# A change to a kernel

A Trainium2 kernel in Tile. Each change is traced through the code before it is run; then its result is given, and at the end why.

## The inputs

From the reference program:

~~~python
D_MODEL = 1024
BATCH = 1
SEQ = 512
DEPTH = 1
CHUNK = 64
D_BRANCH = D_MODEL // 2
D_CONV = D_BRANCH
CONV_WIDTH = 3
D_RWKV = D_BRANCH
RWKV_HEAD_DIM = 64
RWKV_HEADS = D_RWKV // RWKV_HEAD_DIM
DECAY_LORA = 64
AICL_LORA = 64
GATE_LORA = 128
MEM_LEN = 256
MEM_HEADS = 4
D_MEM = D_BRANCH
MEM_HEAD_DIM = D_MEM // MEM_HEADS
N_BRANCH = 3
D_IN_PROJ = 3 * D_CONV + 3 * D_RWKV + D_MEM
N_GROUPS = 8
EXPERTS_PER_GROUP = 8
N_EXPERTS = N_GROUPS * EXPERTS_PER_GROUP
TOP_K = 2
D_EXPERT = 512
ROUTE_BLOCK = 128
NORM_EPS = 1e-6
GN_EPS = 64e-5
kernel_name = "hybrid_conv_rwkv7_memxattn_hmoe_block"
~~~

The reference program's inputs, by name, type and shape:

~~~text
x: float32 [1, 512, 1024]
mem: float32 [1, 256, 1024]
g_mix: float32 [1, 1024]
g_mem: float32 [1, 1024]
w_in: float32 [1, 1024, 3584]
conv_w: float32 [1, 512, 3]
mu_rkv: float32 [1, 3, 512]
mu_wag: float32 [1, 3, 1024]
w_lora1: float32 [1, 1024, 64]
w_lora2: float32 [1, 64, 512]
w0: float32 [1, 512]
a_lora1: float32 [1, 1024, 64]
a_lora2: float32 [1, 64, 512]
a0: float32 [1, 512]
g_lora1: float32 [1, 1024, 128]
g_lora2: float32 [1, 128, 512]
k_k: float32 [1, 512]
k_a: float32 [1, 512]
r_k: float32 [1, 8, 64]
ln_x_w: float32 [1, 512]
ln_x_b: float32 [1, 512]
w_kv_mem: float32 [1, 1024, 1024]
w_branch: float32 [1, 3, 512, 1024]
w_gate: float32 [1, 1024, 3072]
b_gate: float32 [1, 3072]
w_o: float32 [1, 1024, 1024]
g_ffn: float32 [1, 1024]
w_router_group: float32 [1, 1024, 8]
b_router_group: float32 [1, 8]
w_router_expert: float32 [1, 1024, 64]
b_router_expert: float32 [1, 64]
w_exp_gate: float32 [1, 64, 1024, 512]
w_exp_up: float32 [1, 64, 1024, 512]
w_exp_down: float32 [1, 64, 512, 1024]
g_final: float32 [1024]
~~~

## The kernel

This version passes the check below. Parts that the changes do not touch are left out, as marked.

~~~python
from contextlib import ExitStack
from itertools import chain, islice
import concourse.bass as bass
import concourse.tile as tile
from concourse import mybir
from concourse._compat import with_exitstack
F32 = mybir.dt.float32
F32R = mybir.dt.float32r
I32 = mybir.dt.int32
U32 = mybir.dt.uint32
AF = mybir.ActivationFunctionType
OP = mybir.AluOpType
AX = mybir.AxisListType
BF = mybir.dt.bfloat16
PSUM = bass.MemoryType.PSUM
T, D, MEM = 512, 1024, 256
NT, ND = T // 128, D // 128
HD, C, NC = 64, 64, 8
DEC = 0.6065306597126334
EPS, GN_EPS = 1e-6, 64e-5
def _spans(widths):
    out, o = {}, 0
    for n, w in widths:
        out[n] = (o, o + w)
        o += w
    return out, o
_COLS = [("g_mix", 8), ("g_mem", 8), ("mu_wag", 24), ("conv_w", 12), ("mu_rkv", 12), ("w0", 4),
         ("a0", 4), ("k_k", 4), ("k_a", 4), ("r_k", 4), ("b_gate", 24), ("g_ffn", 8)]
PV, NPV = _spans(_COLS)
_CC = [("bones", 128), ("mask_e", 128), ("mask_o", 128), ("strict", 64), ("id2", 64)]
CC, NCC = _spans(_CC)
_RC = [("iota", 128), ("tri", 128), ("e64", 64), ("b16", 16)]
RC, NRC = _spans(_RC)
NG, NO = 32, 16
CAP = 64
EV, OD = slice(0, 64), slice(64, 128)
@with_exitstack
def block_kernel(ctx, tc, I, out, dbg=None):
    nc = tc.nc
    const = ctx.enter_context(tc.tile_pool(name="const", bufs=1))
    pv = const.tile([128, NPV], F32, name="pv")
    ident = const.tile([128, 128], F32, name="ident")
    sr = const.tile([128, 1], F32, name="sr")
    one = const.tile([128, 1], F32, name="one")
    nc.vector.memset(one, 1.0)
    nc.scalar.activation(sr, one, AF.Sqrt)
    def par(name, i=0, n=None):
        a, b = PV[name]
        return pv[:, a + i:(b if n is None else a + i + n)]
    def f(ap):
        return ap.bitcast(F32)
    cnt = [0]
    psum = ctx.enter_context(tc.tile_pool(name="psum", bufs=1, space=PSUM))
    pro = ctx.enter_context(ExitStack())
    keep = pro.enter_context(tc.tile_pool(name="keep", bufs=1))
    wpool = {"f": pro.enter_context(tc.tile_pool(name="wf", bufs=2))}
    def split(hi, lo, src):
        nc.scalar.activation(hi, src, AF.Copy)
        nc.vector.tensor_tensor(lo, src, f(hi), op=OP.subtract)
    def split_w(src, shape, tag="f"):
        n = 3 if tag == "f" else 2
        wh = wpool[tag].tile([128] + shape, F32R, name="wh", bufs=n)
        wl = wpool[tag].tile([128] + shape, F32R, name="wl", bufs=n)
        nc.scalar.activation(wh, src, AF.Copy)
        cnt[0] += 1
        eng = nc.gpsimd if cnt[0] % 3 else nc.vector
        eng.tensor_tensor(wl, src, f(wh), op=OP.subtract)
        return wh, wl
    def mm3(ps, wh, wl, xh, xl, nk, first=True, last=True, skip=False):
        for k in range(nk):
            for i, (w, x) in enumerate(((wh, xh), (wh, xl), (wl, xh))):
                nc.tensor.matmul(ps, w(k), x(k), start=first and k == 0 and i == 0,
                                 stop=last and k == nk - 1 and i == 2, skip_group_check=skip)
    def dense_t(ps, t, xh, xl, nk=8, tag="f", first=True, last=True, skip=False):
        for k0 in range(0, nk, 4):
            wh, wl = split_w(t[:, k0:k0 + 4], [4, 128], tag)
            mm3(ps, lambda k: wh[:, k], lambda k: wl[:, k], lambda k: xh(k0 + k), lambda k: xl(k0 + k), 4,
                first=first and k0 == 0, last=last and k0 + 4 == nk, skip=skip)
    def fetch(src, nk=8, tag="f"):
        ts = []
        for k0 in range(0, nk, 4):
            ts.append(wpool[tag].tile([128, 4, 128], F32, name="wsrc", bufs=4))
            nc.sync.dma_start(ts[-1], src[:, k0:k0 + 4])
        return ts
    def dense(ps, src, xh, xl, nk=8, tag="f", first=True, ts=None):
        for k0 in range(0, nk, 4):
            t = ts[k0 // 4] if ts else fetch(src[:, k0:k0 + 4], 4, tag)[0]
            dense_t(ps, t, lambda k: xh(k0 + k), lambda k: xl(k0 + k), 4, tag, first and k0 == 0, k0 + 4 == nk, not first)
    def acc_r(nm="pr", n=T):
        return psum.tile([128, n], F32, name=nm, bufs=2)
    z = [keep.tile([128, T], F32, name=f"z{m}") for m in range(ND)]
    keep2 = pro.enter_context(ExitStack())
    yk = keep2.enter_context(tc.tile_pool(name="yk", bufs=1))
    yr = [yk.tile([128, T], F32, name=f"yr{k}") for k in range(4)]
    hpool = pro.enter_context(ExitStack())
    wpool["r"] = hpool.enter_context(tc.tile_pool(name="wr", bufs=2))
    big = hpool.enter_context(tc.tile_pool(name="big", bufs=1))
    hh = big.tile([128, ND, T], F32R, name="hh")
    hl = big.tile([128, ND, T], F32R, name="hl")
    H1 = lambda k: hh[:, k]
    H2 = lambda k: hl[:, k]
    def rows(xs, src, *ts):
        for t in ts:
            nc.sync.dma_start(xs[:, t], src[t * 128:(t + 1) * 128])
    def norm_t(pool, xs, n, g, th, tl):
        ss = pool.tile([128, n], F32, name="ss")
        for t in range(n):
            junk = pool.tile([128, D], F32, name="junk")
# ... lines 109 to 112 left out
            nc.scalar.activation(s, s, AF.Sqrt)
            nc.vector.tensor_scalar(xs[:, t], xs[:, t], s, None, op0=OP.mult)
        nk = 4 // n
        for k0 in range(0, ND, nk):
            ps = psum.tile([128, nk, n, 128], F32, name="pr" if k0 // nk % 2 else "pt", bufs=2)
            for t in range(n):
                for k in range(nk):
                    nc.tensor.transpose(ps[:, k, t], xs[:, t, (k0 + k) * 128:(k0 + k + 1) * 128], ident)
            for k in range(k0, k0 + nk):
                pf = ps[:, k - k0].rearrange("p a b -> p (a b)")
                nc.scalar.activation(th[:, k], pf, AF.Copy, scale=par(g, k, 1))
                nc.vector.scalar_tensor_tensor(tl[:, k], pf, par(g, k, 1), f(th[:, k]), op0=OP.mult, op1=OP.subtract)
    rw = hpool.enter_context(tc.tile_pool(name="rw", bufs=1))
    cst = rw.tile([128, NCC], F32, name="cst")
    bones, mask_e, mask_o, strict, id2 = (cst[:, CC[n][0]:CC[n][1]] for n, _ in _CC)
    fil = hpool.enter_context(tc.tile_pool(name="fil", bufs=1))
    def kept(nm, o, n=4, dt=F32R):
        return [keep.tile([128, T], dt, name=f"{nm}{k}", tag=f"y{o + k}") for k in range(n)]
    ymh, yml = kept("ymh", 0), kept("yml", 4)
    with ExitStack() as attn:
        kv = attn.enter_context(tc.tile_pool(name="kv", bufs=1))
        km = kv.tile([128, 2, 4, MEM], F32R, name="km")
        vm = kv.tile([128, 2, 2, 512], F32R, name="vm")
        with tc.tile_pool(name="xin", bufs=1) as xin, tc.tile_pool(name="mem", bufs=1) as mp:
            mh = mp.tile([128, ND, MEM], F32R, name="mh")
            ml = mp.tile([128, ND, MEM], F32R, name="ml")
            xm = mp.tile([128, 2, D], F32, name="xm")
            xs = xin.tile([128, NT, D], F32, name="xs")
            rows(xm, I["mem"], 0)
            nc.scalar.dma_start(ident, I["ident"])
            rows(xm, I["mem"], 1)
            nc.scalar.dma_start(pv, I["pv"])
            wk = [fetch(I["w_k"][0], 8, "r")]
            rows(xs, I["x"], 0, 1)
# ... lines 147 to 149 left out
            for h in range(4):
                ps = acc_r("pr", MEM)
                dense(ps, I["w_k"][h], lambda k: mh[:, k], lambda k: ml[:, k], tag="r",
                      ts=wk[h] if h < 2 else None)
                split(km[:, 0, h], km[:, 1, h], ps)
            norm_t(xin, xs, NT, "g_mix", hh, hl)
            pvs = [psum.tile([128, T], F32, name=nm) for nm in ("pc", "pco")]
            for k in range(ND):
                wv = wpool["r"].tile([128, 512], F32, name="wv", tag="wsrc", bufs=4)
# ... lines 159 to 165 left out
            for m in range(2):
                split(vm[:, 0, m], vm[:, 1, m], pvs[m])
        at = attn.enter_context(tc.tile_pool(name="att", bufs=1))
        sc = 128.0 ** -0.5
        ah = at
        for h in range(4):
            q = ah.tile([128, 2, T], F32R, name="q", bufs=2)
            ps = acc_r("pr")
            dense(ps, I["w_in"][24 + h], H1, H2, tag="r")
            split(q[:, 0], q[:, 1], ps)
            P = ah.tile([128, NT, MEM], F32, name="P", bufs=2)
            st = ah.tile([128, 2, NT], F32, name="st", bufs=2)
            for t2 in range(2):
                ps = psum.tile([128, 2, MEM], F32, name="pt", bufs=2)
# ... lines 180 to 184 left out
                nc.vector.tensor_reduce(s[:, 0], ps, axis=AX.X, op=OP.max)
                nc.vector.tensor_scalar(s[:, 0], s[:, 0], -sc, None, op0=OP.mult)
                for i in range(2):
                    nc.scalar.activation(P[:, 2 * t2 + i], ps[:, i], AF.Exp, scale=sc, bias=s[:, 0, i:i + 1],
                                         accum_out=s[:, 1, i:i + 1])
                nc.vector.reciprocal(s[:, 1], s[:, 1])
                for i in range(2):
                    nc.vector.tensor_scalar(P[:, 2 * t2 + i], P[:, 2 * t2 + i], s[:, 1, i:i + 1], None, op0=OP.mult)
            PT = ah.tile([128, 2, 2, T], F32R, name="PT")
            for m in range(2):
                ps = acc_r("pr")
                for t in range(NT):
                    nc.tensor.transpose(ps[:, t * 128:(t + 1) * 128], P[:, t, m * 128:(m + 1) * 128], ident)
                split(PT[:, 0, m], PT[:, 1, m], ps)
            ps = acc_r("pr")
            hs = slice(h * 128, (h + 1) * 128)
            mm3(ps, lambda k: vm[:, 0, k, hs], lambda k: vm[:, 1, k, hs], lambda k: PT[:, 0, k], lambda k: PT[:, 1, k], 2)
            split(ymh[h], yml[h], ps)
    nc.scalar.dma_start(cst, I["cst"])
    tw = rw.tile([128, T], F32, name="tw")
    sgt = rw.tile([128, T], F32, name="sgt")
    w2 = rw.tile([128, 2, 512], F32, name="w2")
    nc.sync.dma_start(w2[0:64, 0], I["w_lora2"])
    nc.sync.dma_start(w2[64:128, 0], I["a_lora2"])
    nc.sync.dma_start(w2[:, 1], I["g_lora2"])
    with tc.tile_pool(name="lora", bufs=1) as lo:
        w1 = lo.tile([128, 8, 256], F32, name="w1")
        for nm, c0, n in (("w_lora1", 0, 64), ("a_lora1", 64, 64), ("g_lora1", 128, 128)):
            nc.sync.dma_start(w1[:, :, c0:c0 + n], I[nm].rearrange("(k p) c -> p k c", p=128))
        wq = lo.tile([128, 8, 256], F32, name="wq")
        mu = par("mu_wag").rearrange("p (i k) -> p i k", i=3)
        for i, (c0, n) in enumerate(((0, 64), (64, 64), (128, 128))):
            nc.vector.tensor_tensor(wq[:, :, c0:c0 + n], w1[:, :, c0:c0 + n],
                                    mu[:, i].unsqueeze(2).to_broadcast([128, 8, n]), op=OP.mult)
        nc.vector.tensor_tensor(w1, w1, wq, op=OP.subtract)
        for i in range(2):
            cs = slice(i * 128, (i + 1) * 128)
            ps = acc_r()
            dense_t(ps, wq[:, :, cs], H1, H2, tag="r")
            qs = lo.tile([128, 1 + T], F32, name="qs", bufs=2)
            nc.vector.memset(qs[:, 0:1], 0.0)
            nc.scalar.activation(qs[:, 1:], ps, AF.Copy)
            ps = acc_r()
            dense_t(ps, w1[:, :, cs], H1, H2, tag="r")
            if i == 0:
                nc.vector.tensor_tensor(tw, ps, qs[:, 0:T], op=OP.add)
                nc.scalar.activation(tw[0:64], tw[0:64], AF.Tanh)
            else:
                nc.vector.tensor_tensor(sgt, ps, qs[:, 0:T], op=OP.add)
                nc.scalar.activation(sgt, sgt, AF.Sigmoid)
    omu = rw.tile([128, 12], F32, name="omu")
    nc.vector.tensor_scalar(omu, par("mu_rkv"), -1.0, 1.0, op0=OP.mult, op1=OP.add)
    lnw = rw.tile([128, 4, HD], F32, name="lnw")
    lnb = rw.tile([128, 4, HD], F32, name="lnb")
    for nm, t in (("ln_x_w", lnw), ("ln_x_b", lnb)):
        v = I[nm].rearrange("o (q e j c) -> o q e j c", q=2, e=2, j=2)
        for e, rows in ((1, EV), (0, OD)):
            nc.scalar.dma_start(t[rows].rearrange("p (q j) c -> p q j c", q=2),
                                v[:, :, e].to_broadcast([64, 2, 2, HD]))
    def rwkv_pass(rp, ps_):
        AR = rp.tile([128, 2, NC, 4, C], F32, name="AR")
        E2 = rp.tile([128, 2, 2, NC, 128], F32, name="E2")
        U = rp.tile([128, 2, NC, C], F32, name="U", tag="uy")
        V = rp.tile([128, 2, 64 + T + 64], F32, name="V")
        bon = rp.tile([128, 2, NC], F32, name="bon")
        nc.vector.memset(V[:, :, 0:64], 0.0)
        nc.vector.memset(V[:, :, 64 + T:], 0.0)
        for j in range(2):
            p = 2 * ps_ + j
            def two(nm):
                t = rp.tile([128, 2, T], F32, name=nm, tag="b4", bufs=4)
                return t[:, 0], t[:, 1]
            r, kx = two("rk")
            for i, dst in ((1, kx), (0, r), (2, V[:, j, 64:64 + T])):
                ps = acc_r()
                dense(ps, I["w_in"][12 + 4 * i + p], H1, H2, tag="r")
                sh = rp.tile([128, 1 + T], F32, name="sh")
                nc.vector.memset(sh[:, 0:1], 0.0)
                nc.scalar.activation(sh[:, 1:], ps, AF.Copy, scale=par("mu_rkv", 4 * i + p, 1))
                nc.vector.scalar_tensor_tensor(dst, ps, omu[:, 4 * i + p:4 * i + p + 1], sh[:, 0:T],
                                               op0=OP.mult, op1=OP.add)
            sg, ai = two("sa")
            twh = rp.tile([128, 2, T], F32R, name="twh", tag="BK")
            split(twh[:, 0], twh[:, 1], tw)
            w2p = w2[:, 0].rearrange("p (q e j c) -> p q j e c", q=2, e=2, j=2)[:, ps_, j]
            wah, wal = split_w(w2p, [2, 64], "r")
            for rows, dst, b in ((EV, sg, "w0"), (OD, ai, "a0")):
                ps = acc_r()
                mm3(ps, lambda k: wah[rows].rearrange("p e c -> p (e c)"), lambda k: wal[rows].rearrange("p e c -> p (e c)"),
                    lambda k: twh[rows, 0], lambda k: twh[rows, 1], 1)
                nc.scalar.activation(dst, ps, AF.Sigmoid, bias=par(b, p, 1))
            cum, WI = two("cw")
            for c in range(NC):
                cs = slice(c * C, c * C + C)
                nc.vector.tensor_tensor_scan(cum[:, cs], one.to_broadcast([128, C]), sg[:, cs], 0.0, OP.mult, OP.add)
            nc.scalar.activation(WI, cum, AF.Exp, scale=-DEC)
            nc.vector.tensor_tensor(sg, cum, sg, op=OP.subtract)
            nc.scalar.activation(sg, sg, AF.Exp, scale=-DEC)
            nc.scalar.activation(cum, cum, AF.Exp, scale=DEC)
            WE, IW = sg, cum
            sq, kk = two("sk")
            nc.scalar.activation(sq, kx, AF.Square, scale=par("k_k", p, 1))
            ps = acc_r()
            nc.tensor.matmul(ps, bones, sq, start=True, stop=True)
            nc.vector.tensor_scalar(sq, ps, 1e-24, None, op0=OP.max)
            nc.vector.reciprocal(sq, sq)
            nc.scalar.activation(sq, sq, AF.Sqrt)
            nc.vector.scalar_tensor_tensor(kk, kx, par("k_k", p, 1), sq, op0=OP.mult, op1=OP.mult)
            nc.vector.tensor_scalar(sq, ai, 1.0, par("k_a", p, 1), op0=OP.subtract, op1=OP.mult)
            nc.vector.scalar_tensor_tensor(kx, sq, 1.0, kx, op0=OP.add, op1=OP.mult)
            nc.vector.tensor_tensor(ai, kk, ai, op=OP.mult)
            nc.vector.scalar_tensor_tensor(sq, r, par("r_k", p, 1), kx, op0=OP.mult, op1=OP.mult)
            pb = psum.tile([128, NC], F32, name="pr", bufs=2)
            for c in range(NC):
# ... lines 299 to 302 left out
            BK = rp.tile([128, NC, 2, C], F32, name="BK", tag="BK")
            def ch(t, rows):
                return t[rows].rearrange("p (c t) -> p c t", t=C)
            for rows, sa, sd, sr, sb, sk in ((EV, 0, 1, 2, 0, 1), (OD, 3, 2, 1, 1, 0)):
                nc.vector.scalar_tensor_tensor(AR[rows, j, :, sa], ch(kk, rows), -1.0, ch(WE, rows),
                                               op0=OP.mult, op1=OP.mult)
                nc.vector.tensor_tensor(BK[rows, :, sb], ch(ai, rows), ch(IW, rows), op=OP.mult)
                nc.vector.tensor_tensor(BK[rows, :, sk], ch(kx, rows), ch(IW, rows), op=OP.mult)
                nc.vector.tensor_tensor(AR[rows, j, :, sr], ch(r, rows), ch(WI, rows), op=OP.mult)
                nc.gpsimd.tensor_tensor(AR[rows, j, :, sd], id2[rows].unsqueeze(1).to_broadcast([64, NC, C]),
                                        ch(WI, rows)[:, :, C - 1:C].to_broadcast([64, NC, C]), op=OP.mult)
            for c2 in range(NC // 2):
                cc = slice(2 * c2, 2 * c2 + 2)
                pts = [psum.tile([128, 2, 256], F32, name="pt", bufs=2) for e in range(2)]
                for i in range(2):
                    c = 2 * c2 + i
                    for e, rows in ((0, EV), (1, OD)):
                        nc.tensor.matmul(pts[e][:, i, 0:192], BK[rows, c].rearrange("p s t -> p (s t)"),
                                         AR[rows, j, c, e:e + 3].rearrange("p s t -> p (s t)"),
                                         start=True, stop=True)
                for e, rows, krows, ca, cdr, sa, msk in ((0, EV, OD, 0, 64, 0, mask_e), (1, OD, EV, 128, 0, 3, mask_o)):
                    pt = pts[e]
                    nc.scalar.activation(U[rows, j, cc], pt[rows, :, ca:ca + 64], AF.Copy)
                    nc.vector.tensor_tensor(E2[:, j, e, cc], pt[:, :, cdr:cdr + 128],
                                            msk.unsqueeze(1).to_broadcast([128, 2, 128]), op=OP.mult)
                    nc.vector.tensor_tensor(AR[krows, j, cc, sa], pt[krows, :, ca:ca + 64],
                                            strict[krows].unsqueeze(1).to_broadcast([64, 2, C]), op=OP.mult)
        NB = 2 * NC
        Uf = U.rearrange("p j c t -> p (j c) t")
        Ub = rp.tile([128, 32, 32], F32, name="Ub", tag="b4", bufs=4)
        Xb = rp.tile([128, 32, 32], F32, name="Xb", tag="b4", bufs=4)
# ... lines 334 to 341 left out
        for s in range(31):
            n = 31 - s
            tmp = rp.tile([128, 256], F32, name="tmp")
# ... lines 345 to 348 left out
        X1 = rp.tile([128, 32, 32], F32, name="X1", tag="b4", bufs=4)
        XT = Ub
        Xt = rp.tile([128, NB, C], F32, name="Xt")
        nc.vector.transpose(XT.rearrange("p a b -> p (a b)"), Xb.rearrange("p a b -> p (a b)"))
        nc.vector.transpose(X1.rearrange("p a b -> p (a b)"), Xb.rearrange("p t k -> p k t"))
        for b in range(4):
            rows = slice(32 * b, 32 * b + 32)
            o = (b % 2) * 32
            nc.scalar.activation(Xt[rows, :, o:o + 32], XT[rows, :, 0:NB].rearrange("k t c -> k c t"), AF.Copy)
            if b % 2:
                nc.gpsimd.memset(Xt[rows, :, 0:32], 0.0)
        W2 = rp.tile([128, NB, 32], F32, name="W2", tag="b4", bufs=4)
        for e in range(2):
            r0, r1 = slice(64 * e, 64 * e + 32), slice(64 * e + 32, 64 * e + 64)
            pw = psum.tile([128, NB, 32], F32, name="pr", bufs=2)
            for c in range(NB):
                nc.tensor.matmul(pw[r1, c], Uf[r0, c, 32:64], X1[r0, :, c], start=True, stop=True)
            nc.scalar.activation(W2[r1], pw[r1], AF.Copy)
            pw = psum.tile([128, NB, 32], F32, name="pr", bufs=2)
            for c in range(NB):
                nc.tensor.matmul(pw[r0, c], W2[r1, c], Xt[r1, c, 32:64], start=True, stop=True)
            nc.scalar.activation(Xt[r0, :, 32:64], pw[r0], AF.Copy)
        Y = rp.tile([128, NC, 2, HD], F32, name="Y", tag="uy")
        bv = rp.tile([128, NC, 2, HD], F32, name="bv", tag="b4", bufs=4)
        RV = {}
        def window(w):
            pw = psum.tile([128, 2, 128], F32, name="pr", bufs=2)
            for j in range(2):
                nc.tensor.transpose(pw[:, j], V[:, j, 64 + w * C:64 + w * C + 128], ident)
            if w < NC - 1:
                RV[w + 1] = rp.tile([128, 2, 2, 2, HD], F32, name="RV", bufs=3)
                nc.scalar.activation(RV[w + 1][OD, :, 0], pw[OD, :, 0:64].unsqueeze(2).to_broadcast([64, 2, 2, HD]), AF.Copy)
            if w >= 0:
                nc.scalar.activation(RV[w][EV, :, 1], pw[EV, :, 64:128].unsqueeze(2).to_broadcast([64, 2, 2, HD]), AF.Copy)
                for rows, e in ((EV, 1), (OD, 0)):
                    nc.gpsimd.tensor_tensor(bv[rows, w], RV[w][rows, :, e, 0],
                                            bon[rows, :, w:w + 1].to_broadcast([64, 2, HD]), op=OP.mult)
        window(-1)
        window(0)
        for c in range(NC):
            R = RV[c]
            pch = psum.tile([128, 3, 2, 64], F32, name="pc")
            pco = psum.tile([128, 2, 64], F32, name="pco")
            RH = rp.tile([128, 2, HD], F32, name="RH")
            HE = ((0, EV, OD), (1, OD, EV))
            for e, rows, krows in HE:
                kr = slice(0, 128) if c else krows
                for j in range(2):
                    nc.tensor.matmul(pch[rows, 0, j], AR[kr, j, c, 3 * e], R[kr, j, e, 0], start=True, stop=True)
# ... lines 398 to 401 left out
            nc.vector.tensor_copy(R[EV, :, 0, 1], pch[EV, 1])
            nc.scalar.activation(R[OD, :, 1, 1], pch[OD, 1], AF.Copy)
            if c + 1 < NC:
                window(c + 1)
            for e, rows, _ in HE:
                for j in range(2):
                    o = pco[:, j] if e else pch[:, 2, j]
                    nc.tensor.matmul(o, E2[:, j, e, c], R[:, j, e, 1], start=True, stop=c == 0)
                    if c:
                        nc.tensor.matmul(o, AR[rows, j, c, 1:3].rearrange("p s t -> p (s t)"), R[rows, j, e, 0],
                                         start=False, stop=True)
            if c < NC - 1:
                nc.vector.tensor_copy(RV[c + 1][EV, :, 0, 0], pch[EV, 2])
                nc.scalar.activation(RV[c + 1][OD, :, 1, 0], pco[OD], AF.Copy)
            nc.vector.tensor_copy(Y[OD, c], pch[OD, 2])
            nc.scalar.activation(Y[EV, c], pco[EV], AF.Copy)
        st = rp.tile([128, 2, NC, 2], F32, name="st")
        Yq = rp.tile([128, NC, 2, HD], F32, name="Yq", tag="b4", bufs=4)
        bc = lambda a: a.unsqueeze(3).to_broadcast([128, NC, 2, HD])
        nc.vector.tensor_reduce(st[:, 0], Y, axis=AX.X, op=OP.add)
        nc.vector.tensor_scalar(st[:, 1], st[:, 0], 1.0 / HD, None, op0=OP.mult)
        nc.vector.tensor_tensor(Y, Y, bc(st[:, 1]), op=OP.subtract)
        nc.scalar.activation(Yq, Y, AF.Square)
        nc.vector.tensor_reduce(st[:, 0], Yq, axis=AX.X, op=OP.add)
        nc.vector.tensor_scalar(st[:, 1], st[:, 0], 1.0 / HD, GN_EPS, op0=OP.mult, op1=OP.add)
        nc.vector.reciprocal(st[:, 1], st[:, 1])
        nc.scalar.activation(st[:, 1], st[:, 1], AF.Sqrt)
        lw = lnw[:, 2 * ps_:2 * ps_ + 2].unsqueeze(1).to_broadcast([128, NC, 2, HD])
        lb = lnb[:, 2 * ps_:2 * ps_ + 2].unsqueeze(1).to_broadcast([128, NC, 2, HD])
        nc.gpsimd.tensor_tensor(bv, bv, lb, op=OP.add)
        nc.vector.tensor_tensor(Y, Y, bc(st[:, 1]), op=OP.mult)
        nc.vector.tensor_tensor(Y, Y, lw, op=OP.mult)
        nc.vector.tensor_tensor(Y, Y, bv, op=OP.add)
        sgh = rp.tile([128, 2, T], F32R, name="sgh", tag="BK")
        split(sgh[:, 0], sgh[:, 1], sgt)
        g2h, g2l = split_w(w2[:, 1, ps_ * 256:ps_ * 256 + 256], [256], "r")
        for i in range(2):
            m = 2 * ps_ + i
            ps = acc_r()
            ms = slice(i * 128, i * 128 + 128)
            mm3(ps, lambda k: g2h[:, ms], lambda k: g2l[:, ms], lambda k: sgh[:, 0], lambda k: sgh[:, 1], 1)
            nc.scalar.activation(yr[m], ps, AF.Copy)
        for half in range(2):
            ps = psum.tile([128, 4, 2, C], F32, name="pr", bufs=2)
            for c in range(4):
                nc.tensor.transpose(ps[:, c].rearrange("p e t -> p (e t)"),
                                    Y[:, half * 4 + c].rearrange("p j i -> p (j i)"), ident)
            for i in range(2):
                g = yr[2 * ps_ + i][:, half * 256:half * 256 + 256].rearrange("p (c t) -> p c t", t=C)
                nc.vector.tensor_tensor(g, ps[:, :, 1 - i], g, op=OP.mult)
    with tc.tile_pool(name="rp", bufs=1) as rp:
        rwkv_pass(rp, 0)
        rwkv_pass(rp, 1)
    def gate(n, m, dst):
        ps = acc_r("pf")
        dense(ps, I["w_gate"][8 * n + m], H1, H2)
        nc.scalar.activation(dst, ps, AF.Sigmoid, bias=par("b_gate", 8 * n + m, 1))
    def proj(n, m, yh, yl, g, first, eng=nc.gpsimd):
        ps = acc_r("pf")
        dense(ps, I["w_branch"][8 * n + m], lambda k: yh[k], lambda k: yl[k], 4)
        if first:
            nc.vector.tensor_tensor(g, ps, g, op=OP.mult)
        else:
            nc.vector.tensor_tensor(g, ps, g, op=OP.mult)
            eng.tensor_tensor(z[m], z[m], g, op=OP.add)
    for m in range(ND):
        gate(2, m, z[m])
    for m in range(ND):
        proj(2, m, ymh, yml, z[m], True)
    ych, ycl = kept("ych", 0), kept("ycl", 4)
    for ct in range(4):
        ps = acc_r("pf")
        dense(ps, I["w_in"][4 + ct], H1, H2)
        cu = fil.tile([128, T + 2], F32, name="cu")
        nc.vector.memset(cu[:, 0:2], 0.0)
        nc.scalar.activation(cu[:, 2:], ps, AF.Copy)
        ps = acc_r("pf")
        dense(ps, I["w_in"][8 + ct], H1, H2)
        nc.vector.tensor_tensor(cu[:, 2:], ps, cu[:, 2:], op=OP.mult)
        cv = fil.tile([128, T], F32, name="cv")
        nc.vector.tensor_scalar(cv, cu[:, 0:T], par("conv_w", ct, 1), None, op0=OP.mult)
        for i in (1, 2):
            nc.vector.scalar_tensor_tensor(cv, cu[:, i:i + T], par("conv_w", 4 * i + ct, 1), cv,
                                           op0=OP.mult, op1=OP.add)
        ps = acc_r("pf")
        dense(ps, I["w_in"][ct], H1, H2)
        nc.vector.tensor_tensor(cv, ps, cv, op=OP.mult)
        split(ych[ct], ycl[ct], cv)
    for m in range(ND):
        g = fil.tile([128, T], F32, name="g", bufs=2)
# ... lines 492 to 497 left out
    late = ctx.enter_context(tc.tile_pool(name="late", bufs=1, side="right"))
    nb = late.tile([128, 65], I32, name="nb")
    gft = late.tile([128, 8], F32, name="gft")
    nc.scalar.dma_start(gft, I["g_ffn"].rearrange("o (p k) -> p (o k)", p=128))
    rc = late.tile([128, NRC], F32, name="rc")
    nc.scalar.dma_start(rc, I["rc"])
    iota, tri, e64, b16 = (rc[:, RC[n][0]:RC[n][1]] for n, _ in _RC)
    rb = late.tile([128, 72], F32, name="rb")
    nc.scalar.dma_start(rb, I["b_r"].to_broadcast([128, 72]))
    identb = late.tile([128, 128], BF, name="identb")
    nc.vector.tensor_copy(identb, ident)
    nov = late.tile([128, NO + 1], I32, name="nov")
    sl = late.tile([128, 2, NT], F32, name="sl")
    vals = late.tile([128, 2, NT, 6], BF, name="vals")
    RING = (6, 1, 1)
    ring = [ctx.enter_context(tc.tile_pool(name="ringa", bufs=1, side="right"))]
    nload = [0]
    ready = []
    def slot(shape):
        i = nload[0] % sum(RING)
        nload[0] += 1
        return ring[0 if i < RING[0] else 1 if i < RING[0] + RING[1] else 2].tile(shape, F32, name=f"w{i}")
    def wload(src, parts=1):
        w = slot([128, 4096])
        n = 4096 // parts
        ready.append(w)
        for i in range(parts):
            nc.sync.dma_start(w[:, i * n:i * n + n], src[:, i * n:i * n + n])
            yield
    def w_in_p(w, e):
        return w[e].rearrange("(p k) c -> p (k c)", p=128)
    def group_loads(g, parts=1):
        for n in ("w_exp_gate", "w_exp_up", "w_exp_down"):
            ld = [wload(w_in_p(I[n], 2 * g + a), parts) for a in range(2)]
            yield from zip(*ld) if g == NG - 1 else chain(*ld)
    def ahead(n):
        for _ in range(n):
            next(first)
    first = chain(group_loads(0, 4), group_loads(1, 4))
    yrl = [late.tile([128, T], F32R, name="yrl0", tag="acc")]
    zl = [late.tile([128, T], F32R, name="zl0", tag="l2")]
    yrh, zh = [], []
    yp = ExitStack()
    ypool = yp.enter_context(tc.tile_pool(name="yp", bufs=1))
    for k in range(4):
        if k:
            yrl.append(yk.tile([128, T], F32R, name=f"yrl{k}", tag=f"yr{k - 1}"))
        yrh.append(ypool.tile([128, T], F32R, name=f"yrh{k}"))
        split(yrh[k], yrl[k], yr[k])
    for m in range(ND):
        proj(1, m, yrh, yrl, G1[m], False, nc.vector)
        if m:
            zl.append(keep.tile([128, T], F32R, name=f"zl{m}", tag=f"z{m - 1}"))
        zh += kept("zh", m, 1)
        split(zh[m], zl[m], z[m])
        ahead(1)
    yp.close()
    keep2.close()
    acc = late.tile([128, NT, D], F32, name="acc", tag="acc")
    xb = ctx.enter_context(tc.tile_pool(name="xb", bufs=1, side="right"))
    xb = [xb.tile([128, NT, ND, 128], BF, name=f"xb{i}") for i in range(3)]
    tp = pro.enter_context(tc.tile_pool(name="tp", bufs=2))
    wr = tp.tile([128, ND, 72], F32, name="wr", bufs=1)
    nc.scalar.dma_start(wr, I["w_r"])
    nc.vector.tensor_tensor(wr, wr, par("g_ffn").unsqueeze(2).to_broadcast([128, ND, 72]), op=OP.mult)
    sqs = tp.tile([128, T], F32, name="sqs", bufs=1)
    lg = psum.tile([128, NT, 80], F32, name="lg", tag="pc")
    for m in range(ND):
        xs = wpool["f"].tile([128, NT, 128], F32, name="xs", tag="wsrc", bufs=4)
        nc.sync.dma_start(xs, I["x"].rearrange("(t p) d -> p t d", p=128)[:, :, m * 128:m * 128 + 128])
        ps = acc_r("pf")
        for t in range(NT):
            nc.tensor.matmul(ps[:, t * 128:(t + 1) * 128], xs[:, t], ident, is_transpose=True,
                             start=t == 0, stop=False, skip_group_check=True)
        dense(ps, I["w_o"][m], lambda k: zh[k], lambda k: zl[k], first=False)
        ahead(2)
        x2t = tp.tile([128, T], F32, name="x2t")
        nc.scalar.activation(x2t, ps, AF.Copy)
        sq = sqs if m == 0 else tp.tile([128, T], F32, name="sq")
        nc.scalar.activation(sq, ps, AF.Square)
        if m == 1:
            sr = tp.tile([128, 1], F32, name="sr", bufs=1)
# ... lines 580 to 585 left out
        if m >= ND - 2:
            s = sqs if m == ND - 2 else sq
            for t in range(NT):
                nc.tensor.matmul(lg[:, t, 72:73], s[:, t * 128:(t + 1) * 128], one, start=False,
                                 stop=m == ND - 1 and t == NT - 1, skip_group_check=True)
        pt = acc_r("pr")
        for t in range(NT):
            nc.tensor.transpose(pt[:, t * 128:(t + 1) * 128], x2t[:, t * 128:(t + 1) * 128], ident)
        nc.scalar.activation(acc[:, :, m * 128:m * 128 + 128], pt.rearrange("p (t c) -> p t c", t=NT), AF.Copy)
        ptv = pt.rearrange("p (t q k) -> p t k q", t=NT, k=ND)
        xv = [x[:, :, :, 16 * m:16 * m + 16] for x in xb]
        d = tp.tile([128, NT, ND, 16], F32, name="d", bufs=1)
        nc.scalar.activation(xv[0], ptv, AF.Copy)
        nc.vector.tensor_tensor(d, ptv, xv[0], op=OP.subtract)
        nc.scalar.activation(xv[1], d, AF.Copy)
        nc.gpsimd.tensor_tensor(xv[2], d, xv[1], op=OP.subtract)
    pro.close()
    mo = ctx.enter_context(tc.tile_pool(name="mo", bufs=1))
    lat = ExitStack()
    lp = lat.enter_context(tc.tile_pool(name="lat", bufs=1))
    ring.append(ctx.enter_context(tc.tile_pool(name="ringb", bufs=1, side="right")))
    ahead(4)
    V = nc.vector
    rs = lp.tile([128, NT], F32, name="rs")
# ... lines 610 to 612 left out
    L = lp.tile([128, NT, 72], F32, name="L")
    for t in range(NT):
        V.scalar_tensor_tensor(L[:, t], lg[:, t, 0:72], rs[:, t:t + 1], rb, op0=OP.mult, op1=OP.add)
    def small(nm, *shape, dt=F32):
        return lp.tile([128] + list(shape), dt, name=nm)
    def last(a, n):
        return a.unsqueeze(len(a.shape)).to_broadcast(list(a.shape) + [n])
    def top(nm, x, n):
        v = small(nm + "v", NT, 8)
        i = small(nm + "i", NT, 8, dt=U32)
        for t in range(NT):
            V.max(v[:, t], x[:, t, 0:n])
        for t in range(NT):
            V.max_index(i[:, t], v[:, t], x[:, t, 0:n])
        return v, i
    eight = iota[:, 0:8].unsqueeze(1).to_broadcast([128, NT, 8])
    gv, gi = top("g", L, 8)
    off = small("off", NT, 8)
    V.tensor_tensor(off, eight, gi[:, :, 0:1].to_broadcast([128, NT, 8]), op=OP.not_equal)
    E = small("E", NT, 64)
# ... lines 633 to 635 left out
    O = small("O", 2, NT, 64, dt=BF)
# ... lines 637 to 639 left out
    A = small("A", NT, 64, dt=BF)
# ... lines 641 to 645 left out
    pos = psum.tile([128, NT + 1, 64], F32, name="pos", tag="pco")
    for t in (NT, 0, 1, 2, 3):
        for u in range(min(t + 1, NT)):
            nc.tensor.matmul(pos[:, t], trib if u == t else oneb, A[:, u], start=u == 0, stop=u == min(t, NT - 1))
    comb = small("comb", 2, NT)
    eg = small("eg", NT, 8)
    V.tensor_tensor(eg, L[:, :, 0:8], gv[:, :, 0:1].to_broadcast([128, NT, 8]), op=OP.subtract)
    nc.scalar.activation(eg, eg, AF.Exp)
    p2 = small("p2", NT)
    V.tensor_tensor(p2, ev[:, :, 1], ev[:, :, 0], op=OP.subtract)
    nc.scalar.activation(p2, p2, AF.Exp)
    sg_ = small("sgs", NT)
# ... lines 658 to 665 left out
    for j in range(3):
        V.tensor_copy(vv[:, :, :, :, j], d)
        if j < 2:
            V.tensor_tensor(d, d, vv[:, :, :, :, j], op=OP.subtract)
    ci = small("ci", 64, dt=I32)
    nc.gpsimd.memset(nb[:, 0:1], 0)
    m64 = small("m64", 1)
    nc.gpsimd.memset(m64, -float(CAP))
    ge = small("ge", 64)
    V.tensor_scalar(ci, pos[:, NT], float(127 - CAP), None, op0=OP.add)
    V.tensor_scalar(nb[:, 1:], ci, -128, None, op0=OP.bitwise_and)
    V.tensor_tensor_scan(ge, m64.to_broadcast([128, 64]), nb[:, 0:64], float(NG * 128), OP.add, OP.add)
    pe = small("pe", NT, 64)
# ... lines 679 to 683 left out
    Os = mo.tile([128, 2, NT, 64], F32, name="Os", tag="ht", bufs=2)
# ... lines 685 to 687 left out
    ring.append(ctx.enter_context(tc.tile_pool(name="ringc", bufs=1)))
    oe = late.tile([128, 2, NT, 128], BF, name="oe", tag="l2")
    iotab = iota.unsqueeze(1).to_broadcast([128, NT, 128])
    def select(at, base):
        oT = mo.tile([128, NT, 128], BF, name="oT", bufs=2)
        sg = mo.tile([128, 2, NT], F32, name="sg", bufs=2)
        V.tensor_scalar(sg, at, base, None, op0=OP.subtract)
        for i in range(2):
            V.tensor_tensor(oe[:, i], iotab, last(sg[:, i], 128), op=OP.is_equal)
        V.tensor_tensor(oT, oe[:, 0], oe[:, 1], op=OP.add)
        xgt = mo.tile([128, ND, 128], F32, name="xgt", bufs=2)
        for k4 in range(0, ND, 4):
            ps = psum.tile([128, 4, 128], F32, name="pt", bufs=2)
# ... lines 701 to 706 left out
        ps = psum.tile([128, 6], F32, name="pf", bufs=2)
# ... lines 708 to 710 left out
        wr = mo.tile([128, 2], F32, name="wr", bufs=2)
        V.tensor_reduce(wr, ps.rearrange("p (c j) -> p c j", j=3), axis=AX.X, op=OP.add)
        oh = mo.tile([128, T], F32R, name="oh", bufs=2)
        ps = acc_r("pf")
        for t in range(NT):
            nc.tensor.matmul(ps[:, t * 128:(t + 1) * 128], oT[:, t], identb, start=True, stop=True)
        nc.scalar.activation(oh, ps, AF.Copy)
        return xgt, wr[:, 0:1], wr[:, 1:2], oh
    def norm(t, gfin):
        o = slot([128, D])
        s = mo.tile([128, 1], F32, name="s", bufs=4)
# ... lines 722 to 725 left out
        if t < 1:
            nc.scalar.activation(o, acc[:, t], AF.Copy, scale=s)
            nc.gpsimd.tensor_tensor(o, o, gfin, op=OP.mult)
        for n in range(2):
# ... lines 730 to 733 left out
    def mlp(sel, wg, wu, wd, rows, gfin=None):
        xgt, wcol, rcol, oh = sel
        pg, pu = (psum.tile([128, 512], F32, name=nm) for nm in ("pc", "pco"))
        for ps, w in ((pg, wg), (pu, wu)):
# ... lines 738 to 741 left out
        hid = mo.tile([128, 512], F32, name="hid", bufs=2)
        nc.scalar.activation(hid, pg, AF.Silu, scale=rcol)
        nc.vector.scalar_tensor_tensor(hid, pu, rcol, hid, op0=OP.mult, op1=OP.mult)
        ht = mo.tile([128, 4, 128], F32, name="ht", bufs=2)
        ps = psum.tile([128, 4, 128], F32, name="pt", bufs=2)
        for k in range(4):
            nc.tensor.transpose(ps[:, k], hid.rearrange("s (p k) -> s k p", k=4)[:, k], ident)
        nc.scalar.activation(ht, ps, AF.Copy)
        if gfin is not None:
            sr = mo.tile([128, 1], F32, name="sr")
            nc.scalar.activation(sr, hid[:, 0:1], AF.Square)
            nc.scalar.activation(sr, sr, AF.Sqrt)
        py = [psum.tile([128, 512], F32, name="pr", bufs=2) for n in range(2)]
# ... lines 755 to 760 left out
        for n in range(2):
            yh = mo.tile([128, 512], F32R, name="yh", bufs=2)
            yl = mo.tile([128, 512], F32R, name="yl", bufs=2)
            nc.scalar.activation(yh, py[n], AF.Copy, scale=wcol)
            nc.vector.scalar_tensor_tensor(yl, py[n], wcol, f(yh), op0=OP.mult, op1=OP.subtract)
            ys.append((yh, yl))
        for t in range(NT):
            for n, (yh, yl) in enumerate(ys):
# ... lines 769 to 772 left out
                nc.vector.tensor_tensor(a, a, pm, op=OP.add)
            if gfin is not None:
                norm(t, gfin)
    def overflow():
        n_over = nc.values_load(nov[0:1, NO:NO + 1], min_val=0, max_val=NO)
        at = mo.tile([128, 2, NT], F32, name="at")
        V.tensor_scalar(at, sl, 128.0 * NG, None, op0=OP.subtract)
        with tc.For_i(0, n_over, 1):
            e = nc.values_load(nov[0:1, 0:1], engines=[mybir.EngineType.SP], min_val=0, max_val=63)
# ... lines 782 to 786 left out
            nload[0] -= 3
            V.tensor_scalar(at, at, 128.0, None, op0=OP.subtract)
            sh = mo.tile([128, NO], I32, name="sh")
            V.tensor_copy(sh[:, 0:NO - 1], nov[:, 1:NO])
            V.tensor_copy(nov[:, 0:NO - 1], sh[:, 0:NO - 1])
    HALF = (slice(0, 64), slice(64, 128))
    for g in range(NG):
        loads = () if g == 0 else first if g == 1 else group_loads(g, 4 if g == NG - 1 else 1)
        if g == NG // 2:
            loads = list(islice(loads, 5)) and loads
# ... lines 797 to 802 left out
        w, ready[:6] = ready[:6], []
        mlp(select(sl, 128.0 * g), w[0:2], w[2:4], w[4:6], HALF, gfin if g == NG - 1 else None)
        if g == 0:
            bs = mo.tile([128, 65], F32, name="bs", tag="oh", bufs=2)
            nof = mo.tile([128, NO + 1], F32, name="nof")
            V.tensor_tensor_scan(bs, one.to_broadcast([128, 65]), nb, 0.0, OP.mult, OP.add)
            V.tensor_scalar(bs, bs, 1.0 / 128, None, op0=OP.mult)
            for h in range(0, NO, 8):
                be = mo.tile([128, 8, 64], F32, name="be", tag="yl", bufs=2)
                V.tensor_tensor(be, bs[:, 1:65].unsqueeze(1).to_broadcast([128, 8, 64]), last(b16[:, h:h + 8], 64), op=OP.is_le)
                V.tensor_reduce(nof[:, h:h + 8], be, axis=AX.X, op=OP.add)
            V.tensor_scalar(nof[:, 0:NO], nof[:, 0:NO], 63.0, None, op0=OP.min)
            V.tensor_copy(nof[:, NO:NO + 1], bs[:, 64:65])
            V.tensor_copy(nov, nof)
def _tiles(w):
    import numpy as np
    k, n = w.shape[0] // 128, w.shape[1] // 128
    return np.ascontiguousarray(w.reshape(k, 128, n, 128).transpose(2, 1, 0, 3))
def _pack(inp):
    import numpy as np
    def nat(v):
        return v.reshape(-1, 128).T
    def pair(v):
        return v.reshape(-1, 2, 2, 2, 64).transpose(0, 1, 3, 2, 4).reshape(-1, 128).T
# ... lines 827 to 854 left out
_WHOLE = ("x", "mem", "w_lora1", "w_lora2", "a_lora1", "a_lora2", "g_lora1", "g_lora2", "ln_x_w", "ln_x_b", "g_ffn",
# ... lines 856 to 877 left out
def kernel(**inputs):
# ... lines 879 to 882 left out
    for n, a in host_arrays(inputs).items():
        arrays[f"in_{n}_dram"] = a
        aps[n] = nc.dram_tensor(f"in_{n}_dram", a.shape, mybir.dt.from_np(a.dtype), kind="ExternalInput").ap()
    out = nc.dram_tensor("out_0_dram", (1, T, D), F32, kind="ExternalOutput").ap()
# ... lines 887 to 891 left out
~~~

## The check

Each version is built for the chip and then run in the instruction-level simulator with its race detector on. The run must end, and the outputs must be finite and agree with the reference within bounds. A version can fail by a data race, a semaphore race, a deadlock, NaN or inf, wrong values, a read of memory that it has not written, or a refusal by the build. The simulator fills memory that was never written with NaN and refuses most reads of bytes that still belong to an earlier tile. Tile gives a tile its slot at its first write; tiles of one tag take their slots in the order in which the code first writes them, while other ready work may be reordered; a deadlock over slots is found when the kernel is built. The race detector takes semaphore waits and drains, with what follows from them, as order. Queue order serves between TensorE's matmuls and transposes, except in the row-tile case below; on another engine it does not order a compute instruction's write after an earlier compute instruction's read, whatever the distance. It also counts as data races, when nothing orders them, two engines on one PSUM bank and 32-partition quadrant, reads included; two matmuls from different row tiles of one tiling mode into one bank and quadrant; and two Pool instructions in which different Q7 cores both read or both write the same 16 partitions, the cores being counted from each operand's start partition. A wait on an engine's compute instruction covers its earlier compute instructions. Most reads of SBUF or PSUM bytes last written under another tensor's name are refused, padding included.

## Change 1, to the kernel above

~~~diff
--- before.py
+++ after.py
@@ -126,6 +126,10 @@
     cst = rw.tile([128, NCC], F32, name="cst")
     bones, mask_e, mask_o, strict, id2 = (cst[:, CC[n][0]:CC[n][1]] for n, _ in _CC)
     fil = hpool.enter_context(tc.tile_pool(name="fil", bufs=1))
+    hpv = rw.tile([128, NPV], F32, name="hpv")
+    def half(name, i):
+        a = PV[name][0] + i
+        return hpv[:, a:a + 1]
     def kept(nm, o, n=4, dt=F32R):
         return [keep.tile([128, T], dt, name=f"{nm}{k}", tag=f"y{o + k}") for k in range(n)]
     ymh, yml = kept("ymh", 0), kept("yml", 4)
@@ -200,6 +204,7 @@
             hs = slice(h * 128, (h + 1) * 128)
             mm3(ps, lambda k: vm[:, 0, k, hs], lambda k: vm[:, 1, k, hs], lambda k: PT[:, 0, k], lambda k: PT[:, 1, k], 2)
             split(ymh[h], yml[h], ps)
+    nc.vector.tensor_scalar(hpv, pv, 0.5, None, op0=OP.mult)
     nc.scalar.dma_start(cst, I["cst"])
     tw = rw.tile([128, T], F32, name="tw")
     sgt = rw.tile([128, T], F32, name="sgt")
@@ -231,7 +236,8 @@
                 nc.scalar.activation(tw[0:64], tw[0:64], AF.Tanh)
             else:
                 nc.vector.tensor_tensor(sgt, ps, qs[:, 0:T], op=OP.add)
-                nc.scalar.activation(sgt, sgt, AF.Sigmoid)
+                nc.scalar.activation(sgt, sgt, AF.Tanh, scale=0.5)
+                nc.vector.tensor_scalar(sgt, sgt, 0.5, 0.5, op0=OP.mult, op1=OP.add)
     omu = rw.tile([128, 12], F32, name="omu")
     nc.vector.tensor_scalar(omu, par("mu_rkv"), -1.0, 1.0, op0=OP.mult, op1=OP.add)
     lnw = rw.tile([128, 4, HD], F32, name="lnw")
@@ -263,7 +269,8 @@
                 nc.scalar.activation(sh[:, 1:], ps, AF.Copy, scale=par("mu_rkv", 4 * i + p, 1))
                 nc.vector.scalar_tensor_tensor(dst, ps, omu[:, 4 * i + p:4 * i + p + 1], sh[:, 0:T],
                                                op0=OP.mult, op1=OP.add)
-            sg, ai = two("sa")
+            sa = rp.tile([128, 2, T], F32, name="sa", tag="b4", bufs=4)
+            sg, ai = sa[:, 0], sa[:, 1]
             twh = rp.tile([128, 2, T], F32R, name="twh", tag="BK")
             split(twh[:, 0], twh[:, 1], tw)
             w2p = w2[:, 0].rearrange("p (q e j c) -> p q j e c", q=2, e=2, j=2)[:, ps_, j]
@@ -272,7 +279,8 @@
                 ps = acc_r()
                 mm3(ps, lambda k: wah[rows].rearrange("p e c -> p (e c)"), lambda k: wal[rows].rearrange("p e c -> p (e c)"),
                     lambda k: twh[rows, 0], lambda k: twh[rows, 1], 1)
-                nc.scalar.activation(dst, ps, AF.Sigmoid, bias=par(b, p, 1))
+                nc.scalar.activation(dst, ps, AF.Tanh, scale=0.5, bias=half(b, p))
+            nc.vector.tensor_scalar(sa, sa, 0.5, 0.5, op0=OP.mult, op1=OP.add)
             cum, WI = two("cw")
             for c in range(NC):
                 cs = slice(c * C, c * C + C)
@@ -441,13 +449,13 @@
             ms = slice(i * 128, i * 128 + 128)
             mm3(ps, lambda k: g2h[:, ms], lambda k: g2l[:, ms], lambda k: sgh[:, 0], lambda k: sgh[:, 1], 1)
             nc.scalar.activation(yr[m], ps, AF.Copy)
-        for half in range(2):
+        for hf in range(2):
             ps = psum.tile([128, 4, 2, C], F32, name="pr", bufs=2)
             for c in range(4):
                 nc.tensor.transpose(ps[:, c].rearrange("p e t -> p (e t)"),
-                                    Y[:, half * 4 + c].rearrange("p j i -> p (j i)"), ident)
+                                    Y[:, hf * 4 + c].rearrange("p j i -> p (j i)"), ident)
             for i in range(2):
-                g = yr[2 * ps_ + i][:, half * 256:half * 256 + 256].rearrange("p (c t) -> p c t", t=C)
+                g = yr[2 * ps_ + i][:, hf * 256:hf * 256 + 256].rearrange("p (c t) -> p c t", t=C)
                 nc.vector.tensor_tensor(g, ps[:, :, 1 - i], g, op=OP.mult)
     with tc.tile_pool(name="rp", bufs=1) as rp:
         rwkv_pass(rp, 0)
@@ -455,14 +463,12 @@
     def gate(n, m, dst):
         ps = acc_r("pf")
         dense(ps, I["w_gate"][8 * n + m], H1, H2)
-        nc.scalar.activation(dst, ps, AF.Sigmoid, bias=par("b_gate", 8 * n + m, 1))
+        nc.scalar.activation(dst, ps, AF.Tanh, scale=0.5, bias=half("b_gate", 8 * n + m))
     def proj(n, m, yh, yl, g, first, eng=nc.gpsimd):
         ps = acc_r("pf")
         dense(ps, I["w_branch"][8 * n + m], lambda k: yh[k], lambda k: yl[k], 4)
-        if first:
-            nc.vector.tensor_tensor(g, ps, g, op=OP.mult)
-        else:
-            nc.vector.tensor_tensor(g, ps, g, op=OP.mult)
+        nc.vector.scalar_tensor_tensor(g, g, 1.0, ps, op0=OP.add, op1=OP.mult)
+        if not first:
             eng.tensor_tensor(z[m], z[m], g, op=OP.add)
     for m in range(ND):
         gate(2, m, z[m])
@@ -549,7 +555,8 @@
         if m:
             zl.append(keep.tile([128, T], F32R, name=f"zl{m}", tag=f"z{m - 1}"))
         zh += kept("zh", m, 1)
-        split(zh[m], zl[m], z[m])
+        nc.scalar.activation(zh[m], z[m], AF.Copy, scale=0.5)
+        nc.vector.scalar_tensor_tensor(zl[m], z[m], 0.5, f(zh[m]), op0=OP.mult, op1=OP.subtract)
         ahead(1)
     yp.close()
     keep2.close()
~~~

### Trace

1. Hunks in order.
 - `hpv = rw.tile([128, NPV], F32)`: a new tag in pool `rw`, plus closure `half(name, i)` returning one column.
 - After the attention block, VectorE writes `hpv` from `pv` times 0.5.
 - `sgt`: Sigmoid becomes Tanh(scale 0.5), then VectorE 0.5·x+0.5.
 - `two("sa")` becomes an explicit tile `sa` with tag `b4`, bufs 4; `sg` and `ai` are its halves.
 - The two lora activations become Tanh with bias `half(b, p)`, followed by one affine over all of `sa`.
 - Loop variable `half` becomes `hf`.
 - `gate`: Tanh, without the affine.
 - `proj`: `(g + 1.0) * ps`, then the add when not first.
 - `zh`/`zl`: a split of 0.5·z.

2. Who writes `hpv` before the first read? `nc.vector.tensor_scalar(hpv, pv, 0.5, None, op0=OP.mult)` covers [128, NPV] and is issued before `rwkv_pass` and every `gate`. `pv` is filled whole by `nc.scalar.dma_start(pv, I["pv"])` in the memory section, which comes earlier. The widths give NPV = 8+8+24+12+12+4·5+24+8 = 116 columns. The largest index is `b_gate` 23, and its span is 24 wide. All reads are in bounds and under the name `hpv`. The VectorE write and ScalarE pointer read are tracked by tile, so a semaphore orders them.

3. Does `hpv` live long enough? It is in `rw`, held by `hpool`. `gate` also reads `H1` and `H2` from `big`, in the same `hpool`, so `hpv` is held as long as what every `gate` already reads. `half` is called only from `gate` and `rwkv_pass`. The calls in left-out lines 492 to 497 are tied by those same `hh`, `hl` reads.

4. Does some name shadow `half`? Inside `rwkv_pass` the old `for half in range(2)` would have made `half` local and broken `half(b, p)` with an unbound local. The diff renames that loop and its three uses: `hf * 4 + c` and `hf * 256:hf * 256 + 256` twice. No printed line in the body of `block_kernel` rebinds `half`. `HALF` is another name. No printed line leaves an old use behind.

5. Does `sa` collide? Later loops, `for rows, sa, sd, sr, sb, sk in ...` and `for e, rows, krows, ca, cdr, sa, msk in ...`, rebind `sa` to an integer. The affine `nc.vector.tensor_scalar(sa, sa, ...)` stands before both, and `sg`, `ai` hold views. At j=1 the tile assignment runs anew before the next use. So the affine always sees the tile.

6. Slots of `b4`. At j=0 the first writes are rk, sa, cw, sk: four tiles in four slots, exactly as before. `sa` has the same shape, tag and bufs as `two` made. At j=1 rk takes a slot when one comes free, after its holder's last reader. The one added accessor of `sa` is the affine, before all other reads of it; it adds no wait on a later tile. No cycle arises.

7. Space. Printed tiles at the RWKV peak, bytes per partition:
 - `const` 480+512+32+32 = 1056; `keep` 16·2048 = 32768; `yk` 8192.
 - `wf` 6144+6144+8192 = 20480; `wr` 4096+4096+8192 = 16384; `big` 32768.
 - `rw` 2048+2048+2048+4096+64+1024+1024 = 12352; `fil` 2080+2048+4096 = 8224. Subtotal 132224.
 - `rp`: AR 16384, E2 16384, uy 4096, V 5120, bon 64, b4 16384, sh 2080, BK 4096, tmp 1024, Xt 4096, RV 6144, RH 512, st 128, in all 76512.
 The total is 208736. The Trainium skill's SBUF page gives 224 KiB less a 16 KiB descriptor scratch, about 208 KiB. About 4,100 bytes remain, and `hpv` takes 464, padded to 480. It fits with about 3,600 left. Tiles in unprinted lines could only be known from those lines. At the attention prologue the sum is about 132224 + 16384 (`kv`) + 28704 (`mem`) + some 20 KiB (`xin`), lower.

8. Arithmetic of the decay and a gates: sigmoid(x + b) = 0.5·tanh(0.5x + 0.5b) + 0.5. The ScalarE form is func(scale·in + bias), so scale 0.5 with bias 0.5·b is right. First trip j=0, pass 0: `half("w0", 0)` for `sg`, `half("a0", 0)` for `ai`; last trip p=3: columns w0+3, a0+3. Both halves are written across 128 partitions and T columns before the affine reads them. The scan then reads `sg` as a true sigmoid. For `sgt`, tanh(0.5x) followed by the affine matches as well.

9. Is precision lost? Near a small sigmoid the affine leaves an absolute error of a few 1e-8, against products with exp(-0.6·cum) over at most 64 steps, so about 1e-6 at worst. The skill's ScalarE page gives tanh a tighter table budget (4 ULP) than sigmoid (40). This does not plausibly break bounds that the passing code met, though expert choice is discrete and a near tie could in principle flip.

10. Branch gates: does each term get factor 2 once? `gate(2, m, z[m])` leaves tanh in `z[m]`. `proj(2, ..., True)` gives (tanh+1)·ps = 2·sigmoid·ps. `proj(1, m, yrh, yrl, G1[m], False, nc.vector)` doubles likewise and adds. Branch 0 runs in the left-out lines 492 to 497; `proj` is the helper that adds a branch into `z`, and the diff leaves those lines alone, so through `gate` and `proj` it too is doubled. Any open-coded form there cannot be seen. Then z = 2·(sum), and `zh` = round(0.5z), `zl` = 0.5z − zh. The consumer `dense(ps, I["w_o"][m], ... zh, ... zl)` sees the old value. No printed line reads `z` elsewhere.

11. Operand rules. `scalar_tensor_tensor(g, g, 1.0, ps, ...)` has one SBUF and one PSUM tensor, within the one-PSUM-input limit of VectorE, with SBUF output. In-place on `g` is exact overlap. Cross-pairing of halves needs a 2-port mode, which a PSUM source excludes. The in-place affines on `sa` and `sgt` overlap exactly too, so each port reads an element before that same element is written. `f(zh[m])` is a float32 view as in `norm_t`.

12. Slots of `zl`. `zl[m]` uses tag `z{m-1}`. For m=1 its first write is the new VectorE instruction after `z[1]` is ready; `z[0]`'s last readers are its own split at m=0, already issued. At m=7 it takes z6. `zl[0]` sits in `late` under `l2`. Readers of `z[m]` are the same count on the same two engines as in `split`. Tile's dependencies supply both waits.

13. PSUM. `proj` reads `ps` in tag `pf` once by VectorE in both branches, as the removed lines did. `gate` reads it once by ScalarE. No bank gains a second concurrent engine.

14. Weighing. No fault follows from the printed lines. The riskiest new access is the bias read of `hpv`, closed by the full-width `tensor_scalar(hpv, pv, 0.5, ...)`. The riskiest value step is the doubled `z`, closed by `scale=0.5` and `0.5` in the new split. Residual doubt lies in the unprinted lines 492 to 497 and the near-full SBUF. The forecast is that the version passes.

Verdict before the run: it passes the check (chance of passing: 91 in 100).

### Result

The version passed the check.

## Why change 1 passed

A near version read memory that it had not written, or went out of bounds:

~~~text
RuntimeError: Attempt to read data for sbuf tensor pv_58 (id: 6) accessed memory that's uninitialized
~~~

From that version to this one:

~~~diff
--- before.py
+++ after.py
@@ -128,5 +128,4 @@
     fil = hpool.enter_context(tc.tile_pool(name="fil", bufs=1))
     hpv = rw.tile([128, NPV], F32, name="hpv")
-    nc.vector.tensor_scalar(hpv, pv, 0.5, None, op0=OP.mult)
     def half(name, i):
         a = PV[name][0] + i
@@ -206,4 +205,5 @@
             mm3(ps, lambda k: vm[:, 0, k, hs], lambda k: vm[:, 1, k, hs], lambda k: PT[:, 0, k], lambda k: PT[:, 1, k], 2)
             split(ymh[h], yml[h], ps)
+    nc.vector.tensor_scalar(hpv, pv, 0.5, None, op0=OP.mult)
     nc.scalar.dma_start(cst, I["cst"])
     tw = rw.tile([128, T], F32, name="tw")
~~~

`hpv` is a scaled copy of `pv`, and `pv` is filled by one DMA inside the attention block, `nc.scalar.dma_start(pv, I["pv"])`. Tile takes dependencies from the order in which the code writes the instructions, so a read placed above that DMA gets no wait on it.

The near version had `nc.vector.tensor_scalar(hpv, pv, 0.5, None, op0=OP.mult)` right after the `hpv` tile was declared, before the DMA. The run stopped with a read of "sbuf tensor pv_58" that is "uninitialized". The message names the tensor but not the reader; the moved line is the only difference between the two versions, so it is the reader.

Here the same line stands after the attention block, just before `nc.scalar.dma_start(cst, I["cst"])`. The DMA is then an earlier writer of all of `pv`, and every printed `half(...)` read comes later still, in `rwkv_pass` and `gate`. That the reader must follow the writer in the code comes from how Tile tracks accesses; the refusal of unwritten bytes comes from the check and the message.

The values hold because sigmoid(x + b) = 0.5·tanh(0.5x + 0.5b) + 0.5. The branch gates leave out the 0.5, and `nc.scalar.activation(zh[m], z[m], AF.Copy, scale=0.5)` with the matching `zl` line restores it once.

On a chip. No chip run of this version is shown, and a pass in the simulator leaves that open.

The trace in hindsight. The forecast was right. Step 2 decided it: it asked who writes `hpv` before the first read, and then who writes `pv` before that, which is exactly where the near version failed. Steps 8 and 10 close the value risk. The sums of step 7 recount to 132224 + 76512 = 208736, with about 4,100 bytes left before `hpv` and about 3,600 after its 480. Step 10 rested on the left-out lines for branch 0, and step 7 on unprinted tiles; the pass settles both for this version, as well as step 9's doubt about precision and near ties on the inputs checked.

To carry over. When a change adds a tile derived from a parameter tile, find the DMA that fills the parameter tile and check that the derivation stands after it in the code, not merely after both tiles are declared.
